# A change to a kernel

A Trainium2 kernel in raw Bass. Each change is traced through the code before it is run; then its result is given, and at the end why.

## The inputs

From the reference program:

~~~python
D_MODEL = 1024
BATCH = 1
SEQ = 256
DEPTH = 2
HEAD_DIM = 64
N_BRANCH = 4
BRANCH_WIDTH = D_MODEL // N_BRANCH
POOL_WINDOWS = (2, 4, 8, 16)
N_POOL_GROUPS = len(POOL_WINDOWS)
POOL_GROUP = BRANCH_WIDTH // N_POOL_GROUPS
CONV_K = 3
MOBA_HEADS = BRANCH_WIDTH // HEAD_DIM
MOBA_BLOCK = 256
MOBA_TOPK = 3
MOBA_Q_CHUNK = 64
FOX_HEADS = BRANCH_WIDTH // HEAD_DIM
FOX_Q_BLOCK = 128
D_FF = 4 * D_MODEL
ROPE_THETA = 500000.0
ROPE_DIM = HEAD_DIM // 4
ALPHA = (2 * DEPTH) ** 0.25
BETA = (8 * DEPTH) ** -0.25
LN_EPS = 1e-5
FORGET_BIAS_INIT = 2.0
IN_SPLIT_WIDTHS = (BRANCH_WIDTH,) * 10 + (FOX_HEADS, N_BRANCH * D_MODEL)
IN_WIDTH = 10 * BRANCH_WIDTH + FOX_HEADS + N_BRANCH * D_MODEL
FORGET_COL0 = 10 * BRANCH_WIDTH
GRID_W = 64
CTX_LEN = 256
DIFF_HEADS = 4
DIFF_V_DIM = 2 * HEAD_DIM
WIN_Q_HEADS = 8
WIN_KV_HEADS = 2
WINDOW = 128
WIN_BLOCK = 128
Q_BLOCK = 128
ROPE_BASE = 10000.0
DIFF_QK_W = DIFF_HEADS * 2 * HEAD_DIM
DIFF_VW = DIFF_HEADS * DIFF_V_DIM
N_GROUPS = 4
def setup_inputs(seed=0):
    out = dict(first_inputs(seed))
    for name, value in second_inputs(seed + 1).items():
        if name != "x":
            out[name + "_2"] = value
    return out
def setup_inputs(seed=0):
    import zlib
    import numpy as np
    out = dict(_drawn_inputs(seed))
    spreads = {}
    factors = {'pool_scale': 6.766,
     'b_up': 6.095,
     'ctx_2': 2.795,
     'attn_lambda_2': 45.306,
     'attn_subln_g_2': 35.561,
     'attn_sink_2': 8.0,
     'hy_conv_b_2': 8.0,
     'hy_ffn_b_2': 6.314,
     'hy_sin_freq_2': 8.0,
     'mod_b_2': 2.842}
    for name, (base, spread) in spreads.items():
        noise = np.random.default_rng([zlib.crc32(name.encode()), seed]).standard_normal(out[name].shape)
        drawn = base * np.exp(spread * noise) if base else spread * noise
        out[name] = jnp.asarray(drawn.astype(out[name].dtype))
    for name, factor in factors.items():
        out[name] = (out[name] * factor).astype(out[name].dtype)
    return out
~~~

## The kernel

This version passes the check below. Parts that the changes do not touch are left out, as marked.

~~~python
import itertools
import math
from contextlib import ExitStack
import numpy as np
import concourse.bass as bass
from concourse import mybir
F32 = mybir.dt.float32
I32 = mybir.dt.int32
ALU = mybir.AluOpType
ACT = mybir.ActivationFunctionType
AX = mybir.AxisListType
P = 128
# ... lines 13 to 15 left out
KC = D // P
# ... lines 17 to 25 left out
BANKS = 6
GROUPED_BANKS = (4, 5, 6, 7)
CAP = 64
# ... lines 29 to 61 left out
def tables():
# ... lines 63 to 102 left out
    put("iota", np.tile(np.arange(CAP), (P, 1)))
# ... lines 104 to 124 left out
    for L in range(4):
# ... lines 126 to 145 left out
def plan_pieces():
# ... lines 147 to 185 left out
    for i, key in enumerate(out):
        s = i % SLOTS
        if key is not None:
# ... lines 189 to 194 left out
def build(nc, a, out):
    pieces, place = plan_pieces()
    ctx = ExitStack()
    with ctx:
        def sb(name, shape, dt=F32):
            return ctx.enter_context(nc.sbuf_tensor(name, shape, dt))
        def sem(name):
            return ctx.enter_context(nc.semaphore(name))
# ... lines 203 to 207 left out
        UT = sb("UT", [P, KC, N])
# ... lines 209 to 214 left out
        modc = sb("modc", [P, 4, 48])
# ... lines 216 to 232 left out
        banks = ctx.enter_context(nc.psum_tensor("banks", [P, BANKS + 2, 512], F32))
        def quarters_back(v):
            return v.rearrange("p (q c) -> p c q", q=4)
        def by_column(v):
            return v.rearrange("p (c q) -> p c q", q=4)
# ... lines 238 to 248 left out
        def S(name, i=0, n=None):
            o, w = SMALL[name]
            return small[:, o + i:o + (w if n is None else i + n)]
        def C(name, i=0, n=None):
            o, w = CONST[name]
            return const[:, o + i:o + (w if n is None else i + n)]
# ... lines 255 to 281 left out
        DY = UT[:, :, :].rearrange("p (t c) n -> p t (c n)", t=TT)
# ... lines 283 to 300 left out
        XG = view(0, 512)
        G = view(512, 512)
        SG = view(4096, 512)
        OH = view(7530, TT, CAP)
        XE = view(7658, 4, 2, CAP)
        HS = view(8170, 4, 2 * CAP)
        PW = view(8682, TT, 2 * CAP)
# ... lines 308 to 343 left out
        kswap_ready = sem("window_keys_copied")
        lamprod_ready = sem("lambda_product_ready")
        lamexp_ready = sem("lambda_exp_ready")
        clamp_ready = sem("diff_clamped")
        square_ready = sem("diff_squared")
        rms_ready = sem("diff_sum_ready")
        rmsstd_ready = sem("diff_std_ready")
        diff_ready = sem("diff_out_ready")
        sine_arg = sem("sine_arg_ready")
        sine_done = sem("sine_done")
        filt_ready = sem("filter_ready")
        hidsum_ready = sem("filter_hidden_ready")
        kstored = sem("filter_spectra_stored")
        rdiag_ready = sem("rms_diagonal_ready")
        spec_ready = sem("product_spectrum_ready")
# ... lines 359 to 364 stand in the diff
        onehot_first = sem("first_onehot_ready")
        zeros_ready = sem("zeros_ready")
        moe = {}
        for L in (2, 3):
            moe[L] = dict(
                g_full={b: sem(f"grouped_full{L}{b}") for b in GROUPED_BANKS},
                g_evicted={b: sem(f"grouped_evicted{L}{b}") for b in GROUPED_BANKS}, g_sum=sem(f"grouped_sum_ready{L}"),
                d_full=[sem(f"dense_full{L}{b}") for b in range(BANKS)],
                d_evicted=[sem(f"dense_evicted{L}{b}") for b in range(BANKS)],
                d_silu=sem(f"dense_silu{L}"), half_read=sem(f"first_half_read{L}"),
                onehot=sem(f"onehot_ready{L}"), scaled=sem(f"gather_scaled{L}"), pw=sem(f"scatter_weights_ready{L}"))
        stored = sem("stored")
        dve_step, act_step, pool_step = sem("dve_step"), sem("act_step"), sem("pool_step")
        NPRO, NREST = 3, 4
        group_of, group_n, group_uses = {}, [0], [0] * (BANKS + 2)
# ... lines 380 to 384 left out
        def take(pe, name, hold=None):
            if hold is None:
                b = group_n[0] % BANKS
                group_n[0] += 1
            else:
                b = BANKS + hold
            if group_uses[b]:
                pe.wait_ge(evicted[b], group_uses[b])
            group_uses[b] += 1
            group_of[name] = (b, group_uses[b])
            return banks[:, b, :]
        def finish(ins, name):
            ins.then_inc(full[group_of[name][0]], 1)
        def filled(eng, name):
            b, use = group_of[name]
            eng.wait_ge(full[b], use)
            return banks[:, b, :]
        def emptied(ins, name):
            ins.then_inc(evicted[group_of[name][0]], 1)
        def wait_evicted(eng, name):
            b, use = group_of[name]
            eng.wait_ge(evicted[b], use)
# ... lines 407 to 409 left out
        SPOT = {"gate": (4, 0), "up": (5, 0), "gather": (6, 0), "weights": (7, 0), "turned": (7, 1), "hidden": (6, 1),
# ... lines 411 to 418 left out
        def units(L):
            us = []
            if L < 2:
                for m in range(2):
                    qc, kc = (8, 10) if m == 0 else (12, 14)
                    for h2, i, r in itertools.product(range(2), range(TT), range(2)):
# ... lines 425 to 433 left out
            else:
# ... lines 435 to 445 left out
                for j, i, m in itertools.product(range(4), range(TT), range(2)):
# ... lines 447 to 488 left out
        def _(pe):
# ... lines 490 to 501 left out
            def keep_busy(bank, n):
                for _ in range(n):
                    mm(bank[:, 0:N], C("ident"), C("rcnt", 0, N), True, True)
# ... lines 505 to 516 left out
            def turn(name, src, ready=None, count=0):
                groups = [(take(pe, name + (c2,) if name[0] == "u" else (name, c2)), c2) for c2 in range(KC // 2)]
                for t in range(TT):
                    if ready is not None:
# ... lines 521 to 531 left out
            def turn_tile(name, src, t, ready=None, count=0, by4=False, hold=False):
                if ready is not None:
                    pe.wait_ge(ready, count)
                for h in range(2):
                    bank = take(pe, (name, t, h), h if hold else None)
                    for c in range(4):
                        cols = src[:, t, 512 * h:512 * h + 512]
                        chunk = quarters(cols)[:, c, :] if by4 else cols[:, c * P:c * P + P]
# ... lines 540 to 548 left out
            def pair_tile(bank, name, w, col, t):
                for c in range(2):
                    for k in range(KC):
                        if c == 0 and k % 4 == 0:
                            wait_evicted(pe, (name, t, k // 4))
                        x = mm(bank[:, c * N + t * P:c * N + t * P + P], w[:, k, col + c * P:col + c * P + P],
                               UT[:, k, t * P:t * P + P], k == 0, k == KC - 1)
# ... lines 556 to 576 left out
            def wview(key, cols=512):
                return piece(pe, key)[:, 0:8 * cols].rearrange("p (k n) -> p k n", n=cols)
# ... lines 579 to 631 left out
            def gated_branch(l, i):
# ... lines 633 to 644 left out
                for k in range(KC):
                    mm(bank[:, 0:N], w[:, k, dc * P:dc * P + P], UT[:, k, :], k == 0, k == KC - 1)
# ... lines 647 to 655 left out
            def output_product(L, wait=None):
                w = [wview(("wo", L, hf)) for hf in range(2)]
                for t in range(TT):
                    for hf in range(2):
                        g = ("wo", L, hf, t)
                        bank = take(pe, g)
                        for k in range(KC):
                            if wait is not None and t + hf == 0:
# ... lines 664 to 668 left out
            def block_one(l):
                if l == 0:
# ... lines 671 to 673 left out
                    def part(n, i):
# ... lines 675 to 677 left out
                        for c in range(2):
                            for k in (2 * n, 2 * n + 1):
                                x = mm(held[g][:, c * N:c * N + N], w[:, k, col + c * P:col + c * P + P], UT[:, k, :],
# ... lines 681 to 704 left out
                for j in range(2, 5):
                    w = wview(("in", l, j))
                    for q in range(2):
                        g = ("in", l, j, q)
                        if (j, q) in ((3, 0), (4, 1)):
                            two_values(g, w, q * N, UT)
                        else:
                            pair_feature(g, w, q * N, UT)
                    release(("in", l, j), g)
                    beside("in", l, j)
                    if j == 2:
# ... lines 716 to 718 left out
                        for k in range(KC):
                            x = mm(bank[0:4, 0:N], wf[:, k, :], UT[:, k, :], k == 0, k == KC - 1)
# ... lines 721 to 748 left out
                for j in range(2, 8):
                    w = wview(("up", l, j))
                    for q in range(2):
                        pair_feature(("up", l, j, q), w, q * N, UT)
# ... lines 753 to 778 left out
                    for t in range(TT):
                        turn_tile(("hc", 2), rows, t, hold=t == 1)
                    release(("ctx", 0, 0), (("hc", 2), 1, 1))
                for j in range(DOWN_BOTH, 8):
                    if j == 7 and l == 0:
                        turn_tile(("u", 1), XN, 0, xn_ready, 5)
                    down_piece(j, (1,))
                release(("dn", l, 7), names[-1])
                beside("dn", l, 6)
            def mixture(L):
                g = ("router", L)
                wr = S("router").rearrange("p (k n) -> p k n", n=NE)
                unread = banks[:, BANKS + 1, :]
                pe.wait_ge(evicted[BANKS + 1], group_uses[BANKS + 1])
                for t in range(TT):
# ... lines 794 to 802 stand in the diff
                        keep_busy(unread, 1)
                finish(x, g)
# ... lines 805 to 813 stand in the diff
                pe.wait_ge(select_ready, L - 1)
                mask = rt_small[:, 8:10, :]
                mm(bank[:, 0:NE], C("tri"), mask[:, 0, :], True, True)
                mm(bank[:, NE:2 * NE], C("ones"), mask[:, 0, :], True, False)
                finish(mm(bank[:, NE:2 * NE], C("tri"), mask[:, 1, :], False, True), g)
                g = ("most", L)
                bank = take(pe, g)
                mm(bank[:, 0:NE], C("ones"), mask[:, 0, :], True, False)
                finish(mm(bank[:, 0:NE], C("ones"), mask[:, 1, :], False, True), g)
                def gather(bank):
                    for t in range(TT):
                        for h in range(2):
                            x = mm(bank[h * CAP:h * CAP + CAP, :], OH[:, t, :], X[:, t, h * 512:h * 512 + 512],
                                   t == 0, t == TT - 1)
                    return x
                def turned(bank, src):
                    for j in range(4):
                        x = nc.tensor.transpose(bank[:, j * P:j * P + P], src[:, j * P:j * P + P], C("ident"))
                    return x
                g = ("g0", L)
                keep_busy(unread, 1)
# ... lines 835 to 845 stand in the diff
                pe.wait_ge(flag_ready, L - 1)
                m = moe[L]
                def slot(s, more):
                    _, use = place[("moe", L, s)]
                    pe.wait_ge(slot_full[s], 16 * use + more)
                    return ring[:, s, :].rearrange("p (k n) -> p k n", n=D)
                def grouped():
                    evicted_until = lambda name, count: pe.wait_ge(m["g_evicted"][SPOT[name][0]], count)
                    def start(name, e):
                        evicted_until(name, evictions_before(name, e))
                        return banks[:, SPOT[name][0], :]
                    def done(x, name):
                        x.then_inc(m["g_full"][SPOT[name][0]], 1)
                    def project(name, first, e):
                        bank = start(name, e)
                        for kh in range(2):
                            w = slot(first + kh, e * 16)
                            for kk in range(KC // 2):
                                k = kh * (KC // 2) + kk
                                for h in range(2):
                                    x = mm(bank[h * CAP:h * CAP + CAP, :], XE[:, kk, kh, :], w[:, kk, h * 512:h * 512 + 512],
                                           k == 0, k == KC - 1)
                            if kh == 0:
                                x.then_inc(m["half_read"], 1)
                        done(x, name)
                    def scatter(last):
                        for n in range(4):
                            t, half = n // 2, slice(n % 2 * CAP, n % 2 * CAP + CAP)
                            x = mm(banks[:, n, :], SW[half, t * P:t * P + P], YS[half, :], False, last)
                            if last and n % 2:
                                x.then_inc(m["g_sum"], 1)
                    wait_evicted(pe, ("x0", L))
                    with pe.Fori(0, NE) as e:
                        evicted_until("turned", 1 + e * 2)
                        project("gate", 0, e)
                        project("up", 2, e)
                        bank = start("gather", e)
                        pe.wait_ge(m["onehot"], e + 1)
                        done(gather(bank), "gather")
                        scatter(False)
                        bank = start("weights", e)
                        pe.wait_ge(m["pw"], e + 1)
                        for t in range(TT):
                            x = nc.tensor.transpose(bank[:, t * P:t * P + P], PW[:, t, :], C("ident"))
                        done(x, "weights")
                        evicted_until("up", evictions("up", e))
                        done(turned(start("hidden", e), G), "hidden")
                        done(turned(start("turned", e), XG), "turned")
                        evicted_until("hidden", evictions("hidden", e))
                        w = [slot(4 + h, e * 16) for h in range(2)]
                        bank = start("down", e)
                        for h in range(2):
                            for j in range(4):
                                for hf in range(2):
                                    x = mm(bank[hf * CAP:hf * CAP + CAP, :], HS[:, j, h * CAP:h * CAP + CAP],
# ... lines 901 to 904 left out
                    keep_busy(banks[:, SPOT["up"][0], :], 8)
                def dense():
                    for n in range(4):
                        mm(banks[:, n, :], SW[:, 0:P], YS, False, True)
                    with pe.Fori(0, NE) as e:
                        wg, wu, wd = ([slot(first + kh, e * 16) for kh in range(2)] for first in (0, 2, 4))
                        for gi in range(8):
                            b, r = gi % BANKS, gi // BANKS
                            pe.wait_ge(m["d_evicted"][b], 1 + r + e * 2)
                            for half, w in ((0, wg), (1, wu)):
                                for k in range(KC):
                                    cols = w[k // 4][:, k % 4, gi // 4 * 512:gi // 4 * 512 + 512]
                                    x = mm(banks[:, b, half * N:half * N + N], quarters(cols)[:, gi % 4, :],
                                           UT[:, k, :], k == 0, k == KC - 1)
# ... lines 919 to 942 left out
            def filter_group(kind, o, hf, i, n):
                g = (kind, o, hf, i, n)
                bank = take(pe, g)
                cols = slice(hf * 512, hf * 512 + 512)
# ... lines 947 to 950 left out
                else:
# ... lines 952 to 955 left out
                    for t in range(TT):
                        x = mm(bank, mats[:, t, i * P:i * P + P], src[:, t, cols], t == 0, t == TT - 1)
# ... lines 958 to 1025 left out
            def attention_block():
# ... lines 1027 to 1037 left out
                for q in range(2):
                    pair_feature(("ain", 2, q, 0), w, q * N, UT)
# ... lines 1040 to 1042 left out
                for t in range(2):
                    values(t, UT)
                release(("ain", 0, 3), ("ain", 3, 1))
                window_keys(0, UT)
# ... lines 1047 to 1051 left out
                for j in range(2):
                    w = wview(("ain", 0, j))
                    for q in range(2):
                        pair_feature(("ain", j, q, 0), w, q * N, UT)
# ... lines 1056 to 1092 left out
                def product(t, hf, ks):
                    if (t, hf) not in out:
                        out[t, hf] = take(pe, ("wo", 2, hf, t))
                    for k in ks:
                        x = mm(out[t, hf], wo_lhs(2, k, t), w[hf][:, k, :], k == 0, k == KC - 1)
                    if ks[-1] == KC - 1:
                        finish(x, ("wo", 2, hf, t))
                pe.wait_ge(diff_ready, 2)
                wait_evicted(pe, ("o", 2, 1, 0))
                product(0, 0, range(0, 6))
                turn_pair(15, two[15])
                product(0, 1, range(0, 6))
                weigh_pair(15, two[15])
                product(1, 0, range(0, 6))
                wait_evicted(pe, ("o", 2, 1, 1))
                product(0, 0, range(6, 8))
                product(0, 1, range(6, 8))
                product(1, 0, range(6, 8))
                product(1, 1, range(0, 8))
                for hf in range(2):
                    release(("wo", 2, hf), ("wo", 2, hf, 1))
            def hyena_block():
# ... lines 1115 to 1118 left out
                for j in range(2, 6):
                    w = wview(("hin", 0, j))
                    for q in range(2):
                        pair_feature(("hin", 0, j, q), w, q * N, UT)
# ... lines 1123 to 1170 left out
        @block.scalar
        def _(act):
            steps = [0]
            def link(ins):
                steps[0] += 1
                ins.then_inc(act_step, 1)
                act.wait_ge(act_step, steps[0])
            A = nc.scalar.activation
            def modulate(name, dst, L, shift, cols=None):
                cols = modc[:, L, :] if cols is None else cols
                for c2 in (0, 1):
                    bank = filled(act, (name, c2))
                    for c in range(2):
                        k = 2 * c2 + c
# ... lines 1185 to 1191 stand in the diff
                    for c in range(4):
# ... lines 1193 to 1198 stand in the diff
                if n >= 2:
                    act.wait_ge(acc_ready, n - 1)
                A(share[:, n % 2, :], w[:, KC - 1, :], ACT.Copy, scale=cact[:, KC - 1:KC]).then_inc(share_ready, 1)
            def first_quarter(n):
                wait_evicted(act, ("ada", 0, n, "x"))
                k = 2 * n
                A(UT[:, k, :], UT[:, k, :], ACT.Identity, bias=modc[:, 0, k:k + 1], scale=modc[:, 0, 8 + k:9 + k])\
                    .then_inc(quarter_ready, 1)
            norms = [0]
            def norm_std(*tiles):
                for t in tiles:
                    norms[0] += 1
                    act.wait_ge(var_ready, norms[0])
                    A(std[:, t:t + 1], mv[:, t, 1:2], ACT.Sqrt, bias=C("eps")).then_inc(std_ready, 1)
            def biased(g, dst, b0):
                bank = filled(act, g)
                for c in range(2):
                    x = A(dst[:, c, :], bank[:, c * N:c * N + N], ACT.Identity, bias=b0[:, c:c + 1])
                emptied(x, g)
            def copied(g, dst):
                emptied(A(dst, filled(act, g), ACT.Copy), g)
            def head_out(l, m):
# ... lines 1221 to 1223 left out
                for c in range(2):
                    x = A(Y[:, 4 + 2 * m + c, :], bank[:, c * N:c * N + N], ACT.Identity, bias=bv[:, c:c + 1])
                emptied(x, g)
            def attention(l):
                two = head_pairs(l)
                for p in range(HEAD_PAIRS + 1):
                    if p < HEAD_PAIRS:
                        for u in two[p]:
                            col = UNIT_BASE[l] + u["n"]
                            act.wait_ge(max_ready, col + 1)
                            A(P1[:, u["n"] % 4, 0:u["nk"]], SM1[:, u["n"] % 2, 0:u["nk"]], ACT.Exp,
                              bias=smax[:, col:col + 1], accum_out=ssum[:, col:col + 1]).then_inc(exp_ready, 1)
# ... lines 1236 to 1238 left out
                    if p:
                        for u in two[p - 1]:
                            g = ("t",) + u["name"]
                            emptied(A(PT1[:, u["n"] % 2, 0:u["nk"]], filled(act, g)[:, 0:u["nk"]], ACT.Copy), g)
                    gate(l, 2 * p + 1)
                head_out(l, 1)
            def gate(l, i):
# ... lines 1246 to 1251 left out
                A(gs[:, i % 2, :], bank[:, 0:N], ACT.Tanh, bias=bhalf[:, 32 * l + i:32 * l + i + 1], scale=0.5)\
                    .then_inc(gate_ready, 1)
            def forget_softplus(l):
                bank = filled(act, ("forget", l))
                x = A(fg[0:4, 0, :], bank[0:4, 0:N], ACT.Identity, bias=S(f"bforget{l}")[0:4, :])
                emptied(x, ("forget", l))
                wait_evicted(act, ("forget", l))
                link(A(fg[0:4, 1, :], fg[0:4, 0, :], ACT.Abs))
                link(A(fg[0:4, 1, :], fg[0:4, 1, :], ACT.Exp, scale=-1.0))
                A(fg[0:4, 1, :], fg[0:4, 1, :], ACT.Ln, bias=C("ones", 0, 1)[0:4, :]).then_inc(softplus_ready, 1)
            def block_one(l):
                if l == 0:
                    norm_std(0, 1)
                    first_share(0)
                    for c2 in range(KC // 2):
                        copied(("u", 0, c2), UT[:, 2 * c2:2 * c2 + 2, :].rearrange("p c n -> p (c n)"))
# ... lines 1268 to 1273 left out
                    A(trig[:, :, :], trig[:, :, :], ACT.Sin).then_inc(trig_ready, 1)
# ... lines 1275 to 1285 left out
                for c in range(2):
                    x = A(Y[:, c, :], bank[:, c * N:c * N + N], ACT.Copy, scale=S(f"pscale{l}", c, 1))
# ... lines 1288 to 1293 left out
                modulate_tile(("v", l), l, 24, 0, (0, 1))
                norm_std(1, 1)
                modulate_tile(("v", l), l, 24, 1, (0,))
                for i in range(16):
# ... lines 1298 to 1301 left out
                    for c in range(2):
                        x = A(rt[:, i % 2, c * N:c * N + N], bank[:, c * N:c * N + N], ACT.Relu,
                              bias=S(f"bup{l}", 2 * i + c, 1))
                    emptied(x, g)
                if l == 0:
                    norm_std(0, 0)
                    wait_evicted(act, ("ada", 1, 3, "x"))
                    modulate_tile(("u", 1), 1, 0, 0, (0, 1))
                    norm_std(1, 1)
                    modulate_tile(("u", 1), 1, 0, 1, (0,))
                else:
                    for t in range(TT):
                        modulate_tile(("hc", 2), 2, 0, t, (0, 1), HC, modx[:, :])
                    norm_std(0, 1)
            def mixture_input(L):
# ... lines 1317 to 1327 stand in the diff
                    def evict(name, e, dst, func=ACT.Copy):
                        b = SPOT[name][0]
                        act.wait_ge(m["g_full"][b], fillings(name, e))
                        src = banks[:, b, 0:dst.shape[1]]
                        if name == "gather":
                            dst, src = quarters_back(dst), by_column(src)
                        A(dst, src, func).then_inc(m["g_evicted"][b], 1)
                    with act.Fori(0, NE) as e:
                        evict("gate", e, SG, ACT.Silu)
                        evict("gather", e, XG)
                        evict("weights", e, SW)
                def dense():
                    with act.Fori(0, NE) as e:
                        for gi in range(8):
                            b, r = gi % BANKS, gi // BANKS
                            act.wait_ge(m["d_full"][b], 1 + r + e * 2)
                            A(sg[:, b, :], banks[:, b, 0:N], ACT.Silu).then_inc(m["d_silu"], 1)
# ... lines 1345 to 1349 left out
            def exponents(u):
# ... lines 1351 to 1354 left out
                src = banks[:, group_of[("s",) + u["name"]][0], :] if u["mask"] is None else dst
                x = A(dst, src, ACT.Exp, bias=smax[:, col:col + 1], accum_out=ssum[:, col:col + 1])
                if u["sink"] is not None:
                    x = A(ssink[:, col:col + 1], u["sink"], ACT.Exp, bias=smax[:, col:col + 1])
# ... lines 1359 to 1366 left out
            def window_keys(n, dst):
                g = ("ain", 4, "k", n)
                emptied(A(dst, filled(act, g)[:, 0:N], ACT.Copy), g)
                g = ("ain", 4, "v", n)
                emptied(A(VC[:, 2 * n:2 * n + 2, 512:640], filled(act, g)[:, 0:N].rearrange("p (t n) -> p t n", n=P),
                          ACT.Copy), g)
            def sine(i):
                act.wait_ge(sine_arg, i + 1)
                r, dst = (HD, hid[:, 0, :]) if i < 2 else (P, hid_sum)
                A(dst[0:r], hid[0:r, 1, :], ACT.Sin).then_inc(sine_done, 1)
            def attention_block():
# ... lines 1378 to 1382 left out
                modulate(("h", 2), UT, 2, 0)
# ... lines 1384 to 1393 left out
                emptied(A(lam[:, 2:4], bank[:, 0:2], ACT.Exp), ("lam", 0))
                two = pairs()
                for p in range(PAIRS):
# ... lines 1397 to 1402 left out
                    if p in (6, 9):
                        b = p // 9
                        act.wait_ge(clamp_ready, b + 1)
                        A(squares[:, b, :], QK[:, 2 * b:2 * b + 2, :].rearrange("p c n -> p (c n)"), ACT.Square)\
                            .then_inc(square_ready, 1)
                    if p == 10:
                        bank = filled(act, ("rms", 0))
                        emptied(A(rms8[:, 0, :], bank[:, 0:8], ACT.Sqrt, bias=C("eps2"), scale=1.0 / P), ("rms", 0))
# ... lines 1411 to 1415 left out
            def hyena_block():
                norm_std(0)
                wait_evicted(act, ("ada", 3, 9, "x"))
                modulate_tile(("h", 3), 3, 0, 0, (0, 1))
                norm_std(1)
                modulate_tile(("h", 3), 3, 0, 1, (0,))
# ... lines 1422 to 1427 left out
            A(cact[:, :], small[:, 0:24], ACT.Silu).then_inc(cact_ready, 1)
            for l in range(2):
                link(A(bhalf[:, 32 * l:32 * l + 32], S(f"bgate{l}"), ACT.Copy, scale=0.5))
# ... lines 1431 to 1438 left out
        def _(dve):
            steps = [0]
            V = nc.vector
            def link(ins):
                steps[0] += 1
                ins.then_inc(dve_step, 1)
                dve.wait_ge(dve_step, steps[0])
# ... lines 1446 to 1452 left out
            def mod_evict(until):
                for n in range(evicted_steps[0], until):
                    L, j, which = MOD_STEPS[n]
                    g = ("ada", L, j, which)
                    dst = modc[:, L, 4 * j:4 * j + 4] if which == "x" else modx[:, 4 * j:4 * j + 4]
# ... lines 1458 to 1471 left out
            def first_quarter(n):
# ... lines 1473 to 1485 left out
                for i in range(2):
                    at = 8 * i + 2 * n
                    x = V.scalar_tensor_tensor(out=modc[:, 0, at:at + 2], in0=bank[:, 2 * i:2 * i + 2], scalar=float(i),
# ... lines 1489 to 1493 left out
                V.tensor_scalar(UT[:, k, :], UT[:, k, :], modc[:, 0, 8 + k:9 + k], modc[:, 0, k:k + 1], ALU.mult, ALU.add)\
# ... lines 1495 to 1529 left out
            def gate_turn(L, i):
                V.transpose(grows[:, 2 * L + i, :], modc[:, L, 16 * i:16 * i + 32]).then_inc(gate_turned, 1)
            norms = [0]
            def half_stats(t, h, src=None):
                return V.bn_stats(bn[:, t, h, :], X[:, t, h * 512:h * 512 + 512] if src is None else src[h])
            def stats(t, halves=(0, 1), src=None):
                for h in halves:
# ... lines 1537 to 1549 left out
            def norm_affine(t, k, halves=(0, 1), src=None):
                stats(t, halves, src)
                dve.wait_ge(lnrow_loaded, 32 * (k + 1))
                x = X[:, t, :]
                if src is None:
# ... lines 1555 to 1566 left out
            def finish_tiles(name, gate, tmp, k, plain=None, between=None):
                dve.wait_ge(grow_loaded, 16 * (2 * gate[0] + gate[1] + 1))
                for t in range(TT):
# ... lines 1570 to 1576 left out
                        link(V.scalar_tensor_tensor(out=xs, in0=xs, scalar=ALPHA, in1=tmp[:, hf, :],
                                                    op0=ALU.mult, op1=ALU.add))
                        if hf == 0:
                            half_stats(t, 0)
                    norm_affine(t, k, halves=(1,))
                    if plain is not None:
                        norm_plain(t, plain)
                    if t == 0 and between is not None:
                        between()
            def modulate(name, dst, L, shift, cols=None):
                cols = modc[:, L, :] if cols is None else cols
                for c2 in (2, 3):
                    bank = filled(dve, (name, c2))
                    for c in range(2):
                        k = 2 * c2 + c
# ... lines 1592 to 1604 stand in the diff
                n = dst.shape[1]
                for c in range(n):
                    x = V.tensor_tensor(tmp[:, c, :], bank[:, c * N:c * N + N], sin, ALU.mult)
                emptied(x, g)
                for c in range(n):
                    x = V.tensor_tensor(dst[:, c, :], dst[:, c, :], cos, ALU.mult)
                link(x)
                for c in range(n):
                    x = V.tensor_tensor(dst[:, c, :], dst[:, c, :], tmp[:, c, :], ALU.add)
                x.then_inc(rope_ready, 1)
                done[0] += 1
                dve.wait_ge(rope_ready, done[0])
            roped = [0]
            def head_largest(u):
                n, nk, g = u["n"], u["nk"], ("s",) + u["name"]
                c = UNIT_BASE[u["name"][0]] + n
                col = smax[:, c:c + 1]
                emptied(V.tensor_tensor_reduce(out=SM1[:, n % 2, 0:nk], in0=filled(dve, g)[:, 0:nk], in1=u["mask"],
                                               scale=1.0, scalar=-3e38, op0=ALU.add, op1=ALU.max, accum_out=col), g)
# ... lines 1624 to 1685 left out
            def block_one(l):
# ... lines 1687 to 1693 left out
                else:
                    wait_evicted(dve, ("ada", l, 3, "x"))
                    modulate_tile(("u", l), l, 0, 1, 1)
# ... lines 1697 to 1746 left out
                modulate_tile(("v", l), l, 24, 1, 1)
# ... lines 1748 to 1759 left out
            def expert_columns(L, o):
                return modc[:, L, o:o + KC].rearrange("p (h k) -> p k h", h=2).unsqueeze(3).to_broadcast([P, 4, 2, CAP])
            def router(L):
# ... lines 1763 to 1808 left out
                link(V.reciprocal(sm, sm))
                V.tensor_tensor(W, W, wide(sm), ALU.mult)
                link(V.memset(posm, -1.0))
                g = ("pos", L)
                bank = filled(dve, g)
                emptied(V.scalar_tensor_tensor(out=posm[:, :, 0:NE], in0=bank[:, 0:2 * NE].rearrange("p (t n) -> p t n", n=NE),
                                               scalar=1.0, in1=rk, op0=ALU.add, op1=ALU.mult), g)
                wait_evicted(dve, g)
                link(V.tensor_scalar(posm[:, :, 0:NE], posm[:, :, 0:NE], -1.0, None, ALU.add))
                for t in range(TT):
                    x = V.tensor_scalar(OH[:, t, :], C("iota"), posm[:, t, 0:1], None, ALU.is_equal)
                x.then_inc(onehot_first, 1)
                most = row(20, 1)
                g = ("most", L)
# ... lines 1823 to 1833 stand in the diff
                for b in range(BANKS):
                    dve.sem_inc(m["d_evicted"][b], 1)
                for b in GROUPED_BANKS:
                    dve.sem_inc(m["g_evicted"][b], 1)
                def grouped():
                    def start(name, e):
                        dve.wait_ge(m["g_full"][SPOT[name][0]], fillings(name, e))
                        return banks[:, SPOT[name][0], :]
                    def done(x, name):
                        x.then_inc(m["g_evicted"][SPOT[name][0]], 1)
                    with dve.Fori(0, NE) as e:
                        for t in range(TT):
                            x = V.tensor_scalar(OH[:, t, :], C("iota"), posm[:, t, bass.ds(e + 1, 1)], None, ALU.is_equal)
                        x.then_inc(m["onehot"], 1)
                        for t in range(TT):
                            for h in range(2):
                                x = V.tensor_scalar(PW[:, t, h * CAP:h * CAP + CAP], C("iota"), posm[:, t, bass.ds(e, 1)],
# ... lines 1851 to 1854 left out
                        done(V.tensor_tensor(quarters_back(G), by_column(SG), by_column(bank), ALU.mult), "up")
                        done(V.tensor_copy(HS.rearrange("p j s -> p (j s)"), start("hidden", e)), "hidden")
                        bank = start("turned", e).rearrange("p (k h s) -> p k h s", h=2, s=CAP)
                        sc, sh = (expert_columns(L, o) for o in (32, 24))
                        V.tensor_tensor(XE, bank, sc, ALU.mult).then_inc(m["scaled"], 1)
                        dve.wait_ge(m["scaled"], e + 1)
                        done(V.tensor_tensor(XE, XE, sh, ALU.add), "turned")
# ... lines 1862 to 1909 left out
            def largest(p, m, u, two):
# ... lines 1911 to 1913 left out
                if u["mask"] is None:
# ... lines 1915 to 1919 left out
                emptied(V.tensor_tensor_reduce(out=P2[:, prob_slot(2, u), :], in0=bank, in1=u["mask"], scale=1.0,
# ... lines 1921 to 1931 left out
            def probabilities(u, two):
# ... lines 1933 to 1936 left out
                if u["sink"] is not None:
                    link(V.tensor_tensor(total, total, ssink[:, c:c + 1], ALU.add))
                x = V.reciprocal(total, total)
                if u["mask"] is None:
# ... lines 1941 to 1982 left out
            def attention_block():
                mod_evict(len(MOD_STEPS))
                wait_evicted(dve, ("ada", 3, 11, "x"))
                for L, i in itertools.product((2, 3), range(2)):
                    gate_turn(L, i)
                modulate(("h", 2), UT, 2, 0)
# ... lines 1989 to 2018 left out
                two = pairs()
                decay = piece(dve, ("hyc", 0, 0))[:, 2048:4096].rearrange("p (t d) -> p t d", d=D)
                for p in range(PAIRS):
                    if p in (6, 9):
                        clamp(p // 9)
                    for m, u in enumerate(two[p]):
                        largest(p, m, u, two)
                    for g in FILTER_STEPS[p]:
                        if g[0] == "ff":
                            kernel_part(g, decay)
                    if p in (14, 15):
                        scaled(p - 14)
                    for u in two[p]:
                        probabilities(u, two[p])
# ... lines 2033 to 2039 stand in the diff
                for j in range(6):
                    for q in range(2):
                        g = ("hin", 0, j, q)
                        bank = filled(dve, g)
                        two = [(4 * j + 2 * q + c, bank[:, c * N:c * N + N]) for c in range(2)]
                        for ch, ps in two:
                            x = V.tensor_scalar(U[:, ch, :], ps, cw[:, 24 + ch:25 + ch], S("hyconvb", ch, 1), ALU.mult, ALU.add)
                        link(x)
                        for ch, ps in two:
                            u = U[:, ch, 1:N]
                            x = V.scalar_tensor_tensor(out=u, in0=ps[:, 0:N - 1], scalar=cw[:, ch:ch + 1], in1=u,
                                                       op0=ALU.mult, op1=ALU.add)
                        link(x)
                        for ch, ps in two:
# ... lines 2054 to 2057 left out
                for o in range(2):
# ... lines 2059 to 2075 left out
                                .then_inc(spec_ready, 1)
                            dve.wait_ge(spec_ready, 4 * o + 2 * hf + kt + 1)
                    for c2 in range(4):
                        g = ("zi", o, c2)
                        bank = filled(dve, g)
                        for c in range(2):
                            ch = 2 * c2 + c
                            x = V.scalar_tensor_tensor(out=ftm[:, 0, c * N:c * N + N], in0=U[:, ch, :],
                                                       scalar=S("hyskip", 8 * o + ch, 1), in1=bank[:, c * N:c * N + N],
                                                       op0=ALU.mult, op1=ALU.add)
                        emptied(x, g)
                        wait_evicted(dve, g)
                        for c in range(2):
                            ch = 2 * c2 + c
                            V.tensor_tensor(U[:, ch, :], ftm[:, 0, c * N:c * N + N], U[:, 8 * (o + 1) + ch, :], ALU.mult)\
# ... lines 2091 to 2097 stand in the diff
                block_one(l)
            attention_block()
            mixture(2)
            hyena_block()
            mixture(3)
        @block.gpsimd
        def _(pool):
            steps = [0]
            G = nc.gpsimd
            def link(ins):
                steps[0] += 1
                ins.then_inc(pool_step, 1)
                pool.wait_ge(pool_step, steps[0])
            def load_lnrow(k):
# ... lines 2112 to 2121 left out
            def gate_row(L, i):
# ... lines 2123 to 2132 left out
                if L >= 2 and i:
                    for h in range(2):
                        G.dma_start(gsplit[h * CAP:h * CAP + CAP, :],
                                    gate_rows[n][512 * h:512 * h + 512].partition_broadcast(CAP)).then_inc(gsplit_loaded, 16)
            def windows(l):
# ... lines 2138 to 2144 left out
                for dst, src, r, c, shift in ((padB, padA, both, 0, 1), (padB, padA, both, 1, 1), (padA, padB, hi, 0, 2),
                                              (padA, padB, both, 1, 2), (padB, padA, both, 1, 4), (padA, padB, hi, 1, 8)):
                    link(G.tensor_tensor(dst[r, c, 16:], src[r, c, 16:], src[r, c, 16 - shift:16 - shift + N], ALU.add))
                rc = C("rcnt").rearrange("p (c n) -> p c n", n=N)
                for r, t in ((lo, padB), (hi, padA)):
                    for c in range(2):
                        link(G.tensor_tensor(t[r, c, 16:], t[r, c, 16:], rc[r, c, :], ALU.mult))
                        x = G.tensor_tensor(PR[r, c, :], t[r, c, 16:], PR[r, c, :], ALU.subtract)
                        if r is hi and c == 1:
# ... lines 2154 to 2165 left out
        def _(sp):
# ... lines 2167 to 2170 left out
            def cols(w, j, n=512):
                return rows(w)[:, :, j * 512:j * 512 + n]
            def source(kind, l, j):
                if kind == "ada":
                    return cols(a["w_ada"][l] if l < 2 else a["mod_w_2"][l - 2], j)
# ... lines 2176 to 2180 left out
                if kind == "wo":
                    return cols(a["w_o"][l] if l < 2 else a["attn_w_out_2"][0] if l == 2 else a["hy_w_out_2"][0], j)
                if kind == "up":
                    return cols(a["w_up"][l], j)
                if kind == "dn":
                    return rows(a["w_down"][l][j * 512:j * 512 + 512])
                if kind == "ain":
                    return cols(a["attn_w_in_2"][0], j, 512 if j < 4 else 256)
                if kind == "hin":
                    return cols(a["hy_w_in_2"][0], j)
# ... lines 2191 to 2204 left out
            def other_experts(L):
# ... lines 2206 to 2208 left out
                with sp.If(fits == 1):
                    with sp.Fori(1, NE) as e:
                        for k, name in enumerate(readers):
                            if name is None:
# ... lines 2213 to 2229 left out
            for key in pieces:
# ... lines 2231 to 2258 left out
                if kind == "moe":
                    dst = ring[:, s, :].rearrange("p (k n) -> p k n", n=D)
                    sp.dma_start(dst, expert(l, j)[:, 0]).then_inc(slot_full[s], 16)
                    if j == SLOTS - 1:
                        other_experts(l)
                        for k, name in enumerate(readers):
                            b = SPOT[name or "gate"][0]
                            released[("moe", l, k)] = (moe[l]["half_read"], 2 * NE - 1 + k // 2) if name is None else \
# ... lines 2267 to 2335 left out
~~~

## The check

Each version is built for the chip and then run in the instruction-level simulator with its race detector on. The run must end, and the outputs must be finite and agree with the reference within bounds. A version can fail by a data race, a semaphore race, a deadlock, NaN or inf, wrong values, a read of memory that it has not written, or a refusal by the build. The simulator fills memory that was never written with NaN and refuses most reads of bytes that still belong to an earlier tile.

## Change 1, to the kernel above

~~~diff
--- before.py
+++ after.py
@@ -359,6 +359,9 @@
         z_ready = sem("hyena_gated_ready")
         hyena_done = sem("hyena_done")
         rlog_ready = sem("router_logits_ready")
+        feature_ready = [sem(f"router_feature_ready{h}") for h in range(2)]
+        first_half_copied = sem("first_tokens_half_copied")
+        first_half_moved = sem("first_tokens_half_modulated")
         rexp_ready = sem("router_exp_ready")
         select_ready = sem("expert_choice_ready")
         flag_ready = sem("mixture_form_ready")
@@ -794,9 +797,11 @@
                     turn_tile(("m", L), X, t, x_ready, 4 * L + t + 1, by4=True)
                     if t == 0:
                         bank = take(pe, g)
-                    keep_busy(unread, 2)
-                    for k in range(KC):
-                        if k % 4 == 0:
+                    keep_busy(unread, 2 - t)
+                    for k in range(KC) if t == 0 else (0, 1, 4, 2, 5, 3, 6, 7):
+                        if t and k % 4 < 3:
+                            pe.wait_ge(feature_ready[k // 4], 3 * (L - 2) + k % 4 + 1)
+                        elif t or k % 4 == 0:
                             wait_evicted(pe, (("m", L), t, k // 4))
                         x = mm(bank[:, t * NE:t * NE + NE], UT[:, k, t * P:t * P + P], wr[:, k, :], k == 0, k == KC - 1)
                     if t == 0:
@@ -805,9 +810,11 @@
                 while group_n[0] % BANKS != 4:
                     group_n[0] += 1
                 pe.wait_ge(zeros_ready, L - 1)
-                for n in range(4):
+                def residual(n):
                     pe.wait_ge(evicted[n], group_uses[n])
                     mm(banks[:, n, :], C("alpha"), X[:, n // 2, n % 2 * 512:n % 2 * 512 + 512], True, False)
+                for n in range(3):
+                    residual(n)
                 keep_busy(unread, 3)
                 g = ("pos", L)
                 bank = take(pe, g)
@@ -835,11 +842,13 @@
                 bank = take(pe, g, 0)
                 pe.wait_ge(onehot_first, L - 1)
                 finish(gather(bank), g)
-                keep_busy(unread, 2)
+                keep_busy(unread, 1)
                 wait_evicted(pe, g)
+                pe.wait_ge(first_half_copied, L - 1)
                 g = ("x0", L)
                 finish(turned(take(pe, g, 1), XG), g)
-                keep_busy(bank, 3)
+                residual(3)
+                pe.wait_ge(first_half_moved, L - 1)
                 for b in range(BANKS):
                     if group_uses[b]:
                         pe.wait_ge(evicted[b], group_uses[b])
@@ -1185,7 +1194,7 @@
                         x = A(dst[:, k, :], bank[:, c * N:c * N + N], ACT.Identity,
                               bias=cols[:, shift + k:shift + k + 1], scale=cols[:, shift + 8 + k:shift + 9 + k])
                     emptied(x, (name, c2))
-            def modulate_tile(name, L, shift, t, halves, dst=UT, cols=None):
+            def modulate_tile(name, L, shift, t, halves, dst=UT, cols=None, each=None):
                 cols = modc[:, L, :] if cols is None else cols
                 for h in halves:
                     bank = filled(act, (name, t, h))
@@ -1193,6 +1202,8 @@
                         k = 4 * h + c
                         x = A(dst[:, k, t * P:t * P + P], bank[:, c * P:c * P + P], ACT.Identity,
                               bias=cols[:, shift + k:shift + k + 1], scale=cols[:, shift + 8 + k:shift + 9 + k])
+                        if each is not None and c < 3:
+                            x.then_inc(each, 1)
                     emptied(x, (name, t, h))
             def first_share(n):
                 w = piece(act, ("ada", 0, n)).rearrange("p (k n) -> p k n", n=512)
@@ -1317,11 +1328,16 @@
                 norm_std(0)
                 modulate_tile(("m", L), L, 24, 0, (0, 1))
                 norm_std(1)
-                modulate_tile(("m", L), L, 24, 1, (0,))
+                modulate_tile(("m", L), L, 24, 1, (0,), each=feature_ready[0])
             def mixture(L):
                 act.wait_ge(rlog_ready, L - 1)
                 A(rt_small[:, 2:4, :], rt_small[:, 0:2, :], ACT.Exp).then_inc(rexp_ready, 1)
-                emptied(A(quarters_back(XG), by_column(filled(act, ("g0", L))), ACT.Copy), ("g0", L))
+                emptied(A(quarters_back(XG)[:, :, 0:2], by_column(filled(act, ("g0", L)))[:, :, 0:2], ACT.Copy), ("g0", L))
+                bank = filled(act, ("x0", L)).rearrange("p (k h s) -> p k h s", h=2, s=CAP)
+                for k in range(4):
+                    x = A(XE[:, k, 1, :], bank[:, k, 1, :], ACT.Identity, bias=modc[:, L, 28 + k:29 + k],
+                          scale=modc[:, L, 36 + k:37 + k])
+                x.then_inc(first_half_moved, 1)
                 act.wait_ge(flag_ready, L - 1)
                 m = moe[L]
                 def grouped():
@@ -1592,13 +1608,15 @@
                         x = V.tensor_scalar(dst[:, k, :], bank[:, c * N:c * N + N], cols[:, shift + 8 + k:shift + 9 + k],
                                             cols[:, shift + k:shift + k + 1], ALU.mult, ALU.add)
                     emptied(x, (name, c2))
-            def modulate_tile(name, L, shift, t, h):
+            def modulate_tile(name, L, shift, t, h, each=None):
                 bank = filled(dve, (name, t, h))
                 for c in range(4):
                     k = 4 * h + c
                     x = V.tensor_scalar(UT[:, k, t * P:t * P + P], bank[:, c * P:c * P + P],
                                         modc[:, L, shift + 8 + k:shift + 9 + k], modc[:, L, shift + k:shift + k + 1],
                                         ALU.mult, ALU.add)
+                    if each is not None and c < 3:
+                        x.then_inc(each, 1)
                 emptied(x, (name, t, h))
             def rotate(g, dst, cos, sin, tmp, done):
                 bank = filled(dve, g)
@@ -1823,11 +1841,13 @@
                 emptied(V.tensor_reduce(most, filled(dve, g)[:, 0:NE], AX.X, ALU.max), g)
                 wait_evicted(dve, g)
                 V.tensor_scalar(flag[:, :], most, float(CAP), None, ALU.is_le).then_inc(flag_ready, 1)
+                V.tensor_copy(quarters_back(XG)[:, :, 2:4], by_column(filled(dve, ("g0", L)))[:, :, 2:4])\
+                    .then_inc(first_half_copied, 1)
                 dve.wait_ge(flag_ready, L - 1)
                 bank = filled(dve, ("x0", L)).rearrange("p (k h s) -> p k h s", h=2, s=CAP)
-                scale, shift = (expert_columns(L, o) for o in (32, 24))
-                link(V.tensor_tensor(XE, bank, scale, ALU.mult))
-                emptied(V.tensor_tensor(XE, XE, shift, ALU.add), ("x0", L))
+                scale, shift = (expert_columns(L, o)[:, :, 0, :] for o in (32, 24))
+                link(V.tensor_tensor(XE[:, :, 0, :], bank[:, :, 0, :], scale, ALU.mult))
+                emptied(V.tensor_tensor(XE[:, :, 0, :], XE[:, :, 0, :], shift, ALU.add), ("x0", L))
             def mixture(L):
                 router(L)
                 m = moe[L]
@@ -2033,7 +2053,7 @@
                     if p in (12, 13):
                         rms_diagonal(p - 12)
                 finish_tiles(lambda t, hf: ("wo", 2, hf, t), (2, 0), wtmp, 4)
-                modulate_tile(("m", 2), 2, 24, 1, 1)
+                modulate_tile(("m", 2), 2, 24, 1, 1, each=feature_ready[1])
             def hyena_block():
                 modulate_tile(("h", 3), 3, 0, 1, 1)
                 cw = S("hyconvw")
@@ -2091,7 +2111,7 @@
                                 .then_inc(z_ready, 1)
                         dve.wait_ge(z_ready, 8 * o + 2 * c2 + 2)
                 finish_tiles(lambda t, hf: ("wo", 3, hf, t), (3, 0), hid_tmp, 6)
-                modulate_tile(("m", 3), 3, 24, 1, 1)
+                modulate_tile(("m", 3), 3, 24, 1, 1, each=feature_ready[1])
             dve.wait_ge(loaded, 16 * NPRO)
             dve.wait_ge(cact_ready, 1)
             for l in range(2):
~~~

### Trace

1. The hunks in order.
- Four new semaphores: `feature_ready[0]`, `feature_ready[1]`, `first_half_copied`, `first_half_moved`.
- PE router: for `t == 1` the k order becomes 0,1,4,2,5,3,6,7, with per-feature waits. `keep_busy` drops to `2 - t`.
- PE: the `alpha` seed is split, with banks 0 to 2 seeded before `pos` and bank 3 seeded later.
- PE after the gather: one filler, a new wait on `first_half_copied`, the `x0` transposes, `residual(3)`, then a wait on `first_half_moved`. `keep_busy(bank, 3)` is gone.
- ACT and DVE `modulate_tile`: optional increment `each` for c = 0, 1, 2.
- ACT `mixture_input` passes `each=feature_ready[0]`.
- ACT `mixture`: copies only quarters 0:2 of `g0` into `XG`, then writes `XE[:, k, 1, :]` from `x0`.
- DVE `router`: copies quarters 2:4 of `g0`, then writes only `XE[:, :, 0, :]` from `x0`.
- The DVE calls for L = 2 and 3 pass `each=feature_ready[1]`.

2. Feature counts. ACT on half 0 adds 1 after k = 0, 1, 2, and the fourth instruction goes to `emptied`. L = 2 gives 1, 2, 3 and L = 3 gives 4, 5, 6. The PE wait is `3 * (L - 2) + k % 4 + 1`: for L = 2 k = 0 needs 1 and k = 2 needs 3; for L = 3 they need 4 and 6. Half 1 gives the same numbers on `feature_ready[1]` for k = 4, 5, 6. For k = 3 and 7, `elif t or ...` takes `wait_evicted` on the half's bank. Each semaphore has one incrementing engine, whose queue the Trainium skill's PSUM page calls strict FIFO. Every UT chunk is written before its read.

3. Accumulation flags. The order 0,1,4,2,5,3,6,7 has start at k = 0 first and stop at k = 7 last. All go to the columns of t = 1 in one bank. For t = 0 the order and waits are the old ones. Sums are complete; only rounding order moves.

4. Does deferring bank 3 break a seed? The group counter is advanced to 4, so `pos` takes bank 4, `most` bank 5, `g0` bank 6, `x0` bank 7. None of these takes bank 3. `residual(3)` waits `evicted[3] >= group_uses[3]`, then seeds from `X[:, 1, 512:1024]` with start True. The expert scatter adds with start False only afterwards on the same queue, and the dense zero product likewise follows. The seed is intact.

5. Filler. `unread` is bank 7, waited on before use. `keep_busy(unread, 1)` precedes the transposes into bank 7 on PE, whose matmuls complete in program order. No reader of bank 7 is released until `x0` finishes. That closes.

6. `XG` halves. `quarters_back` maps q to columns 128q, so ACT writes columns 0 to 255 and DVE writes 256 to 511. PE waits `wait_evicted(pe, g)` for ACT and `first_half_copied >= L - 1` for DVE before reading all 512. With L = 2 that is 1, with L = 3 it is 2, one increment each. The bytes are ordered.

7. `XE` halves. `expert_columns(L, 24)` at (k, h) is column 24 + 4h + k. For h = 1 that is 28 + k, ACT's bias; the scale is 36 + k. DVE takes h = 0. PE waits `first_half_moved` and later the eviction of `x0`, so both halves land before `project`. Values match the old two-step form. The operands are fp32, PSUM source to SBUF, which both engines may do.

8. Could a cycle form? ACT waits for `x0`, which needs `first_half_copied` from DVE. DVE's copy needs `g0` full, preceded by `pos` and `most`, which PE finishes before the gather. DVE then waits its own flag and `x0`. PE needs only those two copies for `x0`. `flag_ready` is raised by DVE ahead of its own copy. No cycle.

9. Do two engines now touch one PSUM bank? For `g0`, ACT issues
`A(quarters_back(XG)[:, :, 0:2], by_column(filled(act, ("g0", L)))[:, :, 0:2], ...)`
and DVE issues `V.tensor_copy(..., by_column(filled(dve, ("g0", L)))[:, :, 2:4])`. Both `filled` calls wait on the same `full[6]` value. ACT has nothing between its exp and this read. DVE has `most` and `flag` before it, work available before the gather finishes. Neither engine waits on the other. Both read bank 6 on all 128 partitions, interleaved columns 4c + q.

10. Is there an ordering that step 9 overlooks? `evicted[6]` from ACT is waited for by PE, not by DVE before its copy; DVE waits only `full[6]` here. `first_half_copied` is waited for only by PE. `flag_ready` is waited for by ACT after its reads. So the bank 6 reads are unordered.

11. The same for `x0`. ACT waits `full[7]` and runs four activations on `bank[:, k, 1, :]`. DVE waits the same `full[7]` and runs `tensor_tensor` on `bank[:, :, 0, :]`. The start event is common, both engines are idle at it because each has just done its half of `g0`, and ACT's four instructions span DVE's read. Four quadrants of one bank are shared. Previously ACT alone read bank 6 and DVE alone read bank 7.

12. Does reading only make it harmless? The bytes differ and nothing is written, so no byte hazard exists. The Trainium skill's PSUM page states that two different engines on one bank and quadrant at once raise a collision, reads against reads and disjoint columns included, with readers mostly getting wrong data. The check counts a PSUM bank conflict as a data race. The older split in `modulate` gives ACT groups 0, 1 and DVE groups 2, 3, distinct banks, so it offers no precedent for sharing.

13. Weighing. Counts, seeds, halves and waits all close. The open place is the pair of unordered ACT and DVE reads, on bank 6 first and then on bank 7, in both mixtures. Whether the detector reports a read-read conflict is the remaining doubt; the printed lines show no order for it. The forecast is a PSUM bank conflict, met at `g0` of L = 2.

Verdict before the run: it fails with a data race (chance of passing: 36 in 100).

### Result

The version failed with a data race.

~~~text
PsumBankConflict: PSUM bank conflict (core 0): Activation READ(banks) and the earlier DVE READ(banks) both use PSUM bank 6, partitions 0-31, and nothing orders them: the earlier instruction is DVE instruction #1562 and engine Activation is only synchronized with DVE instructions through #1559.
Prior Instruction I-9420 : DVE TensorCopy wait:S[bank_full6]>=28 out=[dt.float32@arena_set+256:[[11008, 128], [1, 128], [128, 2]]] in=[dt.float32@banks_set+3074:[[4096, 128], [4, 128], [1, 2]]]  update:S[first_tokens_half_copied]++1
Current Instruction I-6203 : ACT Activation wait:S[bank_full6]>=28 out=[dt.float32@arena_set:[[11008, 128], [1, 128], [128, 2]]] in=[dt.float32@banks_set+3072:[[4096, 128], [4, 128], [1, 2]], 0, 1, 0] func=ActivationFunctionType.Copy  update:S[bank_evicted6]++1
~~~

## Trying a fix

Step 9 found it: DVE #1562 (offset 3074) and the Activation copy (3072) wait only `bank_full6` at 28, while Activation is synchronized with DVE through #1559. Order bank 6 by `evicted[6]`, and step 11's bank 7 by `first_half_moved`; both counts exist, keeping both split halves.

~~~diff
--- before.py
+++ after.py
@@ -1842,8 +1842,10 @@
                 wait_evicted(dve, g)
                 V.tensor_scalar(flag[:, :], most, float(CAP), None, ALU.is_le).then_inc(flag_ready, 1)
+                wait_evicted(dve, ("g0", L))
                 V.tensor_copy(quarters_back(XG)[:, :, 2:4], by_column(filled(dve, ("g0", L)))[:, :, 2:4])\
                     .then_inc(first_half_copied, 1)
                 dve.wait_ge(flag_ready, L - 1)
                 bank = filled(dve, ("x0", L)).rearrange("p (k h s) -> p k h s", h=2, s=CAP)
+                dve.wait_ge(first_half_moved, L - 1)
                 scale, shift = (expert_columns(L, o)[:, :, 0, :] for o in (32, 24))
                 link(V.tensor_tensor(XE[:, :, 0, :], bank[:, :, 0, :], scale, ALU.mult))
~~~

DVE now reads bank 6 after ACT's `emptied` on `g0`, and bank 7 after ACT's last activation on `x0`. ACT needs only `full[6]` and `full[7]` for these, and PE raises the latter after `first_half_copied`, so no cycle forms. `first_half_moved` gains a second waiter at counts 1 and 2. A hidden conflict over `XE` or the reused arena in left-out lines is the remaining risk; a pass is likely. Chance of passing: 86 in 100.

The patched version passed the check.

The run confirms that ordering both pairs of reads lets the version pass; the patched version was not run on a chip. It does not test the two added waits apart, so the bank 7 wait is not proven by itself. The patch cures the fault, and each wait is an order that its pair lacked. It gives up the overlap of the two engines' reads in each bank, while both halves stay split.

## Why change 1 failed

The deciding rule is on the Trainium skill's PSUM page: ScalarE and VectorE must not use one bank and quadrant at the same time, even for two reads of disjoint columns. Before the change, ACT alone evacuated `g0` and DVE alone evacuated `x0`, so neither group had two readers.

A chip would likely be harmed too (not run). One PE completion releases both reads, and the page measured such overlaps raising `PSUM_COLLISION`, mostly with wrong data.

The trace in hindsight. Steps 9 and 10 decided it, and they hold. The first run settled step 13's doubt: the checker does report a conflict between two reads.

Step 11's second place, bank 7, is sound from the code, but no run reported it, and the patched version orders it as well. Its words "ACT's four instructions span DVE's read" are a timing guess; the unordered waits suffice without them. The patched version keeps the feature counts of step 2 and the deferred `residual(3)` of step 4.

To carry over. When a change lets two of TensorE, ScalarE and VectorE use PSUM with no order between them, check that their accesses lie in different banks or quadrants, or order them by semaphores. Two reads count as well, as when the evacuation of one group is divided between ScalarE and VectorE. Disjoint columns, and a shared wait on the producer, give neither.
